# A change to a kernel

A Trainium2 kernel in raw Bass. Each change is traced through the code before it is run; then its result is given, and at the end why.

## The inputs

From the reference program:

~~~python
D_MODEL = 2048
BATCH = 1
SEQ = 256
DEPTH = 1
CTX_LEN = 256
GRID_W = 64
MIX_WIDTH = D_MODEL
MLSTM_HEAD_DIM = 128
MLSTM_HEADS = (MIX_WIDTH // 2) // MLSTM_HEAD_DIM
MLSTM_WIDTH = MLSTM_HEADS * MLSTM_HEAD_DIM
MLSTM_CHUNK = 128
DIFF_V_DIM = 128
DIFF_QK_DIM = DIFF_V_DIM // 2
DIFF_HEADS = (MIX_WIDTH - MLSTM_WIDTH) // DIFF_V_DIM
DIFF_WIDTH = DIFF_HEADS * DIFF_V_DIM
ROPE_FREQS = DIFF_QK_DIM // 4
ROPE_BASE = 10000.0
Q_BLOCK = 128
D_FF = 5632
CONV_W = 3
N_MOD = 6
EPS = 1e-6
OFF_MQ = 0
OFF_MK = MLSTM_WIDTH
OFF_MV = 2 * MLSTM_WIDTH
OFF_MO = 3 * MLSTM_WIDTH
OFF_MG = 4 * MLSTM_WIDTH
OFF_DQ = OFF_MG + 4 * MLSTM_HEADS
OFF_DK = OFF_DQ + DIFF_HEADS * 2 * DIFF_QK_DIM
OFF_DV = OFF_DK + DIFF_HEADS * 2 * DIFF_QK_DIM
IN_COLS = OFF_DV + DIFF_WIDTH
S5_WIDTH = D_MODEL // 4
S5_GROUP = 16
S5_GROUPS = S5_WIDTH // S5_GROUP
S5_STATE = 64
LRU_WIDTH = 3 * D_MODEL // 4
LRU_HEADS = 12
LRU_HEAD_DIM = LRU_WIDTH // LRU_HEADS
CONV_WIDTH = 4
LRU_C = 8.0
MOE_GROUPS = 4
def setup_inputs(seed=0):
    out = dict(first_inputs(seed))
    for name, value in second_inputs(seed + 1).items():
        if name != "x":
            out[name + "_2"] = value
    return out
def setup_inputs(seed=0):
    import zlib
    import numpy as np
    out = dict(_drawn_inputs(seed))
    spreads = {}
    factors = {'conv_qk_b': 19.947,
     'lambda_q1': 200.0,
     'conv_ffn_b': 3.16,
     'norm_mix_w_2': 2.921,
     'b_gate_2': 5.722,
     's5_lam_re_2': 200.0,
     's5_b_re_2': 2.706,
     's5_b_im_2': 2.87,
     's5_c_re_2': 2.853,
     's5_c_im_2': 3.734,
     's5_b_glu_2': 40.933,
     'lru_b_a_2': 26.463,
     'lru_b_x_2': 6.161,
     'b_router_group_2': 39.132,
     'b_router_expert_2': 35.013,
     'norm_final_w_2': 21.508,
     'lambda_q2': 2.678,
     'norm_ffn_w_2': 8.0}
    for name, (base, spread) in spreads.items():
        noise = np.random.default_rng([zlib.crc32(name.encode()), seed]).standard_normal(out[name].shape)
        drawn = base * np.exp(spread * noise) if base else spread * noise
        out[name] = __import__('jax').numpy.asarray(drawn.astype(out[name].dtype))
    for name, factor in factors.items():
        out[name] = (out[name] * factor).astype(out[name].dtype)
    return out
~~~

## The kernel

This version passes the check below. Parts that the changes do not touch are left out, as marked.

~~~python
import math
from contextlib import ExitStack
import numpy as np
import concourse.bass as bass
from concourse import mybir
F32 = mybir.dt.float32
F32R = mybir.dt.float32r
ALU = mybir.AluOpType
ACT = mybir.ActivationFunctionType
AX = mybir.AxisListType
P = 128
D = 2048
KT = D // P
T = 256
TT = T // P
NB = 512
EPS = 1e-6
HEADS = 8
# ... lines 19 to 42 left out
C_ID, C_REV, C_MF, C_MB, C_ROT, C_PAIR, C_IOTA, C_ROW = 0, 128, 256, 384, 512, 640, 642, 658
RANKS = 4
WINDOWS = [[0, 1], [2], [3], [4]]
N_WIN = 5
C_COS, C_SIN, C_PLACE = 664, 920, 1176
N_CONST, N_CONST_ALL = 663, C_PLACE + N_WIN * P
# ... lines 49 to 78 left out
    def __init__(self, name, blocks, slots, dmas=1, stages=("free",), extra=0):
        self.name, self.blocks, self.slots, self.dmas, self.stages = name, blocks, slots, dmas, stages
# ... lines 81 to 101 left out
G = {g.name: g for g in GEMMS}
# ... lines 103 to 116 left out
KB = 1024
TWO_PI = 6.2831845
APPLY = {"h1": 0, "mix": 8, "ffn": 12, "mix2": 16, "lru": 20, "merged": 24}
class Steps:
    def __init__(self, eng, sem):
        self.eng, self.sem, self.n, self.dyn = eng, sem, 0, 0
# ... lines 123 to 126 left out
def program(nc, A):
    ctx = ExitStack()
    base = (nc.sbuf_base + 63) // 64 * 64
    def at(name, shape, off, dt=F32):
        return nc.alloc_sbuf_tensor_at(name, shape, dt, offset=base + off)
    sem_of = {}
    def sem(name):
        if name not in sem_of:
            sem_of[name] = ctx.enter_context(nc.semaphore(name))
        return sem_of[name]
    with ctx:
# ... lines 138 to 140 left out
        A0, B0 = 64 * KB, 128 * KB
# ... lines 142 to 144 left out
        DQ = at("d_q", [P, HEADS, T], A0 + 24 * KB)
        MO = at("m_o", [P, HEADS, T], A0 + 48 * KB)
        QTH = at("q_tanh", [P, 4, T], A0 + 56 * KB)
        MIX = at("mixed", [P, KT, T], A0 + 32 * KB)
        MW = at("m_weights", [P, 2, 4, T], A0)
        MP = at("m_probs", [P, 2, 4, T], A0 + 8 * KB)
        MH = at("m_h", [P, TT, 4, P], A0 + 40 * KB)
        MSQ = at("m_hsq", [P, TT, 4, P], A0 + 44 * KB)
        NUM = at("m_num", [P, 2, TT, 4, P], A0 + 56 * KB)
        DE = at("d_exp", [P, 2, 2, NB], A0)
# ... lines 155 to 165 stand in the diff
        SQW = at("squares_wide", [P, KT, 2, T], A0)
        TMPW = at("h_tmp_wide", [P, 2, 4, T], B0 + 48 * KB)
# ... lines 168 to 180 left out
        GS = at("gates_scan", [HEADS, 3, 2, 2 * T], B0 + 26 * KB)
        WG = at("w_gates", [P, KT, 32], B0 + 38 * KB)
# ... lines 183 to 189 stand in the diff
        DIAGR = at("root_diag", [P, TT, P], B0 + 36 * KB)
        JA = at("sum_junk_a", [P, TT, NB], B0 + 56 * KB)
# ... lines 192 to 241 left out
        TRI = at("triangle", [P, P], A0 + 41 * KB)
# ... lines 243 to 247 left out
        small_at = B0 + 66048
        def small(name, shape, dt=F32):
            nonlocal small_at
            t = at(name, shape, small_at, dt)
# ... lines 252 to 274 stand in the diff
            return COL[:, COL_AT[name][0] + i:COL_AT[name][0] + i + n]
# ... lines 276 to 296 left out
        def to_hi(act, g, i, c):
# ... lines 298 to 301 left out
            act.activation(WHI[:, par, HALVES[0]], RAW[:, r, HALVES[0]], ACT.Copy).then_inc(hi_first, 1)
            wait_slot(act, slot_used, g, i, c, 0)
            act.activation(WHI[:, par, HALVES[1]], RAW[:, r, HALVES[1]], ACT.Copy).then_inc(hi_done, 1)
# ... lines 305 to 352 left out
        def feed(eng, conv, g, stages, steps=None, per=0, beside=None, pre=2, last=None, begin=None, unroll=False):
            n, s = g.blocks, g.slots
            def work(i, b, prev):
                todo = list(stages)
                for q in range(s):
                    if b > 0 or q >= ahead(g):
                        conv(eng, g, i, b * s + q)
                    if beside and (n <= 4 or unroll or b == n - 1):
                        beside(b * s + q)
                    if begin and prev is None:
                        begin(q)
                    if q >= 1 and prev is not None and todo:
                        todo.pop(0)(g, i, prev)
                while prev is not None and todo:
                    todo.pop(0)(g, i, prev)
            work(0, 0, None)
            if n <= 4 or unroll:
                for b in range(1, n):
                    work(0, b, b - 1)
            else:
                n0 = steps.n if steps else 0
                with eng.Fori(0, (n - 2) // 2) as i:
                    if steps:
                        steps.dyn = i * (2 * per)
                    work(i, 1, 0)
                    work(i, 2, 1)
                if steps:
                    assert steps.n == n0 + 2 * per, (g.name, steps.n - n0)
                    steps.dyn, steps.n = 0, n0 + per * (n - 2)
                work(0, n - 1, n - 2)
            if g.next:
                for c in range(min(ahead(g.next), pre)):
                    conv(eng, g.next, 0, c)
            for f in stages[:last]:
                f(g, 0, n - 1)
# ... lines 388 to 391 left out
        def narrow(b, half=0):
# ... lines 393 to 397 left out
        def proj_bank(k):
# ... lines 399 to 405 stand in the diff
        def rows_of(g, b):
# ... lines 407 to 421 left out
        def bank(n, m=NB):
            return PS[:, n * NB:n * NB + m]
        sq_done, ss_done, rec_done, rb_done = sem("sq_done"), sem("ss_done"), sem("rec_done"), sem("rb_done")
        hhi_ready, hlo_ready = sem("hhi_ready"), sem("hlo_ready")
# ... lines 426 to 510 left out
        def _(pool):
            pool.dma_start(COL[:], A["cols"]).then_inc(sem("cols_in"), 16)
            pool.dma_start(CST[:], A["consts"][:, 0:N_CONST]).then_inc(sem("tables_in"), 16)
# ... lines 514 to 518 left out
            pool.dma_start(XIN[:, 1], A["ctxT"].rearrange("p (k t) -> p k t", k=KT)).then_inc(sem("x_in"), 16)
# ... lines 520 to 526 stand in the diff
            pool.dma_start(S5C[:], A["s5_c"].rearrange("p (v k n) -> p v k n", v=2, k=ST_TILES))\
# ... lines 528 to 568 left out
            pool.wait_ge(hlo_ready, APPLY["merged"] + 4)
# ... lines 570 to 572 left out
        def _(act):
# ... lines 574 to 610 left out
            def h1_direct(ch):
                for k in range(4):
                    last = act.activation(H1HI[:, ch, k, :], XIN[:, ch, k, :], ACT.Identity,
                                          scale=SCALES[:, ch, k:k + 1], bias=MODC[:, k, ch:ch + 1])
                last.then_inc(hhi_ready, 1)
            def h1_values(ch):
                s = ch % 2
                act.wait_ge(hlo_ready, ch - 1)
                for j in range(4):
                    k = 4 * (ch // 2) + j
                    last = act.activation(TMPW[:, s, j], XIN[:, s, k, :], ACT.Identity,
                                          scale=SCALES[:, s, k:k + 1], bias=MODC[:, k, s:s + 1])
                last.then_inc(sem("h1_values"), 1)
            def h1_high(ch):
                k4 = slice(4 * (ch // 2), 4 * (ch // 2) + 4)
# ... lines 626 to 636 left out
            def gate_steps(c):
                if c == 4:
                    act.wait_ge(sem("gate_mm"), 1)
                    act.activation(GALL[:], PS[0:4 * HEADS, 6 * NB:7 * NB], ACT.Copy).then_inc(sem("gates_copied"), 1)
                    act.wait_ge(sem("gate_abs"), 1)
                    gabs = GS[:, 0]
                    act.activation(gabs, gabs, ACT.Exp, scale=-1.0).then_inc(sem("gate_ln"), 1)
                    act.wait_ge(sem("gate_ln"), 1)
                    act.activation(gabs, gabs, ACT.Ln, bias=1.0).then_inc(sem("gate_ln"), 1)
                if c == 7:
                    act.wait_ge(sem("gate_em"), 1)
                    em = GROW[:, 2]
                    act.activation(em, em, ACT.Exp, scale=-1.0).then_inc(sem("gate_emt"), 1)
            def conv_in(dst, wide_, col0):
# ... lines 651 to 659 left out
                def s2(g, i, b):
# ... lines 661 to 664 left out
                    act.activation(th, dst[:, 4 * b:4 * b + 4], ACT.Tanh, scale=0.5).then_inc(stage_sem["a2"], 1)
                return [s1, s2]
            def copy_out(dst, wide_, func=ACT.Copy, scale=1.0):
                def s1(g, i, b):
                    wait_block(act, g, i, b)
                    ps = (wide if wide_ else narrow)(g.b0 + b)
                    act.activation(dst(b), ps, func, scale=scale)\
                       .then_inc(stage_sem["free"], 1)
                return [s1]
            feed(act, to_hi, G["mk"], conv_in(MK, True, 8), beside=gate_steps)
            feed(act, to_hi, G["mv"], copy_out(lambda b: MV[:, :, 4 * b:4 * b + 4, 0:128], True))
# ... lines 676 to 682 stand in the diff
                    act.wait_ge(sem("m_pv"), 2 * h + d + 1)
                    ps = bank(6 + d, 258).rearrange("p (u n) -> p u n", u=2)
                    act.activation(NUM[:, d, :, h % 4, :], ps[:, :, 0:128], ACT.Copy)
                    act.activation(STAT[:, 0:16].rearrange("p (d u h) -> p d u h", d=2, u=2)[:, d, :, h % 4],
                                   ps[:, :, 128], ACT.Copy).then_inc(sem("m_num"), 1)
            def m_root(half):
                act.wait_ge(sem("t_var"), half + 1)
                act.activation(STAT[:, 16:24], STAT[:, 16:24], ACT.Sqrt).then_inc(sem("t_root"), 1)
            for h in range(HEADS):
                for d in range(2):
                    act.wait_ge(sem("m_bc"), 2 * h + d + 1)
                    act.wait_ge(sem("m_zero"), 1)
                    if h:
                        act.wait_ge(sem("m_p"), 2 * (h - 1) + d + 1)
# ... lines 697 to 702 left out
                    act.activation(MW[:, d, d, 128 * (1 - d):128 * (1 - d) + 128],
                                   bc[:, 128 * (1 - d):128 * (1 - d) + 128],
                                   ACT.Exp, bias=ACOL[:, d, d, h:h + 1]).then_inc(sem("m_w"), 1)
                if h == 5:
# ... lines 707 to 720 stand in the diff
            def d_copy_t(u):
# ... lines 722 to 724 left out
                act.activation(DPT[:, u % 2].rearrange("p j t -> p (j t)"), bank(4 + u % 2), ACT.Copy)\
# ... lines 726 to 732 stand in the diff
                    d_copy_t(u - 2)
# ... lines 734 to 740 stand in the diff
                act.wait_ge(sem("srow_mm"), 4 * n + c + 1)
                act.activation(SROW[:, c], scale_bank(n, c), ACT.Copy).then_inc(sem("srow"), 1)
            def rows_in(c):
                act.wait_ge(sem("xf_t"), c + 1)
# ... lines 745 to 766 stand in the diff
                    for u in range(TT):
                        last = act.activation(JA[:, u], XT[:, c, u], ACT.Square,
                                              accum_out=STAT[:, 24 + 4 * u + c:25 + 4 * u + c])
                    last.then_inc(sem("xt_sq"), 1)
            def sum_squares(n, ready, st_, row):
                def s1(g, i, b):
# ... lines 773 to 779 left out
                    for u in range(TT):
                        y = halves_of(g.b0 + b, TT)[:, u] if row == 0 and n == 0 else YT[:, b, u]
                        last = act.activation(JA[:, u], y, ACT.Square,
                                              accum_out=STAT[:, row + 4 * u + b:row + 4 * u + b + 1])
# ... lines 784 to 809 left out
                    act.wait_ge(sem("t_var"), 3 + 2 * n + k + 1)
                    act.activation(STAT[:, 40 + 2 * k:42 + 2 * k], STAT[:, 40 + 2 * k:42 + 2 * k], ACT.Sqrt)\
                       .then_inc(sem("t_root"), 1)
# ... lines 813 to 881 left out
            def x_out(g, i, b):
                wait_block(act, g, i, b)
                ps = narrow(g.b0 + b)
                for j in range(4):
                    t = 4 * b + j
                    last = act.activation(XC[:, t], ps[:, j], ACT.Identity, bias=col("lru_conv_b", t),
                                          scale=col("lru_conv_w", 36 + t))
# ... lines 889 to 999 left out
            def x_squares(b):
                if b:
                    act.wait_ge(sem("x_squared"), b)
                for u in range(TT):
# ... lines 1004 to 1007 left out
                    last = act.activation(SQJ[:, u], XTOK[:, u, NB * b:NB * b + NB], ACT.Square,
                                          accum_out=STAT[:, 4 * u + b:4 * u + b + 1])
# ... lines 1010 to 1017 left out
            act.wait_ge(sem("t_var"), 8)
            act.activation(STAT[:, 10:12], STAT[:, 8:10], ACT.Sqrt).then_inc(sem("t_root"), 1)
# ... lines 1020 to 1070 left out
        def _(dve):
# ... lines 1072 to 1083 left out
            def split(b_hi, hi, lo, src):
                for ch in range(4):
                    sl = slice(4 * ch, 4 * ch + 4)
                    dve.wait_ge(hhi_ready, b_hi + ch + 1)
                    dve.tensor_tensor(lo[:, sl], src[:, sl], hi[:, sl].bitcast(F32), ALU.subtract)\
                       .then_inc(hlo_ready, 1)
            def cross_sums(g, i, b):
                dve.wait_ge(sem("xt_in"), b + 1)
# ... lines 1092 to 1095 left out
                for u in range(TT):
                    last = dve.scalar_tensor_tensor(JV[:, u], YT[:, b, u], 1.0, XT[:, b, u], ALU.mult, ALU.mult,
                                                    accum_out=STAT[:, 16 + 4 * u + b:17 + 4 * u + b])
# ... lines 1099 to 1119 left out
            def rows_out(n, g, scale=None):
# ... lines 1121 to 1132 left out
                dve.reciprocal(r1, r1).then_inc(sem("t_var"), 1)
                dve.wait_ge(sem("t_root"), 3 + 2 * n + 1)
# ... lines 1135 to 1140 left out
                dve.reciprocal(r2, r2).then_inc(sem("t_var"), 1)
                x_rows(0)
                dve.wait_ge(sem("t_root"), 3 + 2 * n + 2)
# ... lines 1144 to 1148 left out
                for ch in range(4):
# ... lines 1150 to 1152 left out
                    dve.wait_ge(hhi_ready, at_ + ch + 1)
# ... lines 1154 to 1161 left out
                    last.then_inc(hlo_ready, 1)
            dve.memset(ONES[:], 1.0).then_inc(sem("ones"), 1)
# ... lines 1164 to 1172 left out
            dve.tensor_tensor(c4[:, :, :, 1], C4F[:, 2:4], c4[:, :, :, 0].bitcast(F32), ALU.subtract)\
               .then_inc(sem("c_ready"), 1)
            dve.wait_ge(sem("tables_in"), 64)
            st(dve.tensor_tensor(LAMP[:], LAMV[:, 0:4:2], LAMV[:, 1:4:2], ALU.mult))
# ... lines 1177 to 1183 stand in the diff
               .then_inc(sem("half_b"), 1)
            to_lo(dve, G["mod"], 0, 0)
            to_lo(dve, G["mod"], 0, 1)
            def first_norm(c):
# ... lines 1188 to 1192 left out
                if 0 <= n < 8:
                    s, k4 = n % 2, slice(4 * (n // 2), 4 * (n // 2) + 4)
# ... lines 1195 to 1212 left out
            def h1_low(ch):
                k4 = slice(4 * (ch // 2), 4 * (ch // 2) + 4)
                dve.wait_ge(hhi_ready, ch + 1)
                dve.tensor_tensor(H1LO[:, ch % 2, k4], TMPW[:, ch % 2], H1HI[:, ch % 2, k4].bitcast(F32), ALU.subtract)\
                   .then_inc(hlo_ready, 1)
# ... lines 1218 to 1224 left out
            dve.tensor_tensor(WGL[:], WG[:], WGH[:].bitcast(F32), ALU.subtract).then_inc(sem("wg_lo"), 1)
            for ch in range(2, 6):
                h1_low(ch)
            def gate_steps(c):
# ... lines 1229 to 1242 left out
                if c == 5:
# ... lines 1244 to 1246 left out
                    one = ONES[0:HEADS, 0:1].broadcast_to([HEADS, 2 * T])
# ... lines 1248 to 1309 left out
            dve.scalar_tensor_tensor(SCALES[:, 3], MODC[:, 64:80, 0], 1.0, col("g_pre_ffn", 0, 16), ALU.add, ALU.mult)
# ... lines 1311 to 1316 stand in the diff
            sin2 = ROPE[:, 1].unsqueeze(1).broadcast_to([P, 2, T])
            def rope(r):
                v = DK[:, 2 * r:2 * r + 2, 0, :] if r < 4 else DQ[:, 2 * (r - 4):2 * (r - 4) + 2, :]
# ... lines 1320 to 1331 left out
            ST16 = STAT[:, 0:16]
# ... lines 1333 to 1336 left out
            def m_probs(h):
                for d in range(2):
                    dve.wait_ge(sem("m_w"), 2 * h + d + 1)
                    dve.wait_ge(sem("m_s"), h + 1)
                    if h:
                        dve.wait_ge(sem("m_pv"), 2 * (h - 1) + d + 1)
                    sp_ = PS[:, (h % 2) * 1024:(h % 2) * 1024 + 1024]
# ... lines 1344 to 1371 stand in the diff
                    h = 4 * half + hh
                    at_ = m_transposed(half) + T * hh
                    last = dve.scalar_tensor_tensor(MIX[:, h], PS[:, at_:at_ + T], col("g_mlstm", h), MO[:, h],
                                                    ALU.mult, ALU.mult)
                last.then_inc(sem("mixm_done"), 1)
                dve.wait_ge(sem("mixm_done"), half + 1)
            def d_max(u):
# ... lines 1379 to 1431 stand in the diff
            feed(dve, to_lo, G["wout"], [y_rows, cross_sums], pre=1, last=0)
            last_rows(0, G["wout"])
            rows_out(0, G["wout"])
            def up_stages(part):
# ... lines 1436 to 1675 left out
            def split_mixer(c):
                if c < 4:
                    k4 = slice(4 * ((c + 1) % 4), 4 * ((c + 1) % 4) + 4)
# ... lines 1679 to 1681 left out
            def proj_out(k):
# ... lines 1683 to 1692 left out
                def s2(g, i, b):
                    wait_stage(dve, "free", g, i, b)
                    dve.wait_ge(hlo_ready, APPLY["lru"] + 4)
# ... lines 1696 to 1707 left out
            def split_merged(ch):
                sl = slice(4 * ch, 4 * ch + 4)
                dve.wait_ge(hhi_ready, APPLY["merged"] + ch + 1)
                dve.tensor_tensor(HLO[:, sl], MG[:, sl], HHI[:, sl].bitcast(F32), ALU.subtract).then_inc(hlo_ready, 1)
# ... lines 1712 to 1718 left out
            def x_features(b):
# ... lines 1720 to 1724 left out
            def beside_out2(c):
                if c == 2:
                    dve.wait_ge(sem("router_in"), 32)
                    dve.tensor_tensor(WRN[:], WR[:], col("norm_ffn", 0, KT).unsqueeze(2).broadcast_to([P, KT, 36]), ALU.mult)\
                       .then_inc(sem("wr_n"), 1)
                if c == 3:
                    dve.tensor_scalar(TRI[:], CST[:, C_MF:C_MF + P], 0.0, None, ALU.is_ge).then_inc(sem("tri"), 1)
                if c % 4 == 3 and c > 4:
                    x_features(c // 4 - 1)
            def add_half(g, i, b):
                wait_block(dve, g, i, b)
# ... lines 1736 to 1749 left out
            dve.tensor_scalar(STAT[:, 8:10], STAT[:, 8:10], 1.0 / D, EPS, ALU.mult, ALU.add).then_inc(sem("t_var"), 1)
            dve.wait_ge(sem("t_root"), 8)
# ... lines 1752 to 1763 left out
            def router(c):
                if c == 5:
# ... lines 1766 to 1772 left out
                    dve.tensor_tensor(r(2, 4), gl, r(4, 1).broadcast_to([P, TT, 4]), ALU.subtract).then_inc(sem("r_shift"), 1)
# ... lines 1774 to 1919 left out
        def _(pe):
            pe.sem_inc(slot_used, 2)
            pe.sem_inc(used_first, 2)
            pe.sem_inc(stage_sem["free"], 2)
            ident, rev = CST[:, C_ID:C_ID + P], CST[:, C_REV:C_REV + P]
            def slot(g, i, b, q, products):
                c = b * g.slots + q
                par = (g.m0 + c) % 2
                wait_slot(pe, hi_first, g, i, c, 0)
# ... lines 1929 to 1944 left out
            def by_chunk(n):
                return lambda q: pe.wait_ge(hlo_ready, n + q + 1)
            def by_block(up):
                return lambda q: wait_stage(pe, "d3", up, 0, 2 * q + 1)
            def blocks(g, products, beside=None, ready=None, head=0):
                def one(i, b):
                    pe.wait_ge(stage_sem["free"], mult(i, 2) + (g.base.get("free", 0) + b + 1))
                    w = (g.m0 - G["mk"].m0) // 4 + b
                    if w and (g.extra or g.name == "mq" and b == 0):
                        pe.wait_ge(sem("mod_rest"), w if g.extra else w + 1)
                    for q in range(g.slots):
                        if ready:
                            ready(q)
                        slot(g, i, b, q, products(g, i, b))
                        if beside:
                            beside(b * g.slots + q)
                        if g.extra and q == 1:
                            mod_sums(w, g.base["free"] + b + 2)
                if head:
                    for b in range(head):
                        one(0, b)
                    ready = beside = None
                    with pe.Fori(0, (g.blocks - head) // 2) as i:
                        one(i, head)
                        one(i, head + 1)
                elif g.blocks >= 4 and 2 * g.slots % RING == 0 and not beside:
                    with pe.Fori(0, g.blocks // 2) as i:
                        one(i, 0)
                        one(i, 1)
                else:
                    for b in range(g.blocks):
                        one(0, b)
# ... lines 1977 to 2098 left out
            blocks(G["mk"], weights_still(lambda k: H1HI[:, :, k], lambda k: H1LO[:, :, k], True), gate_rows,
                   ready=lambda q: pe.wait_ge(hlo_ready, 2 * q + 2))
# ... lines 2101 to 2123 left out
            def rotate(r):
# ... lines 2125 to 2131 left out
                pe.matmul(bank(4 + r % 2).rearrange("p (h t) -> p h t", h=2), CST[:, C_ROT:C_ROT + P], v,
                          start=True, stop=True).then_inc(sem("rot"), 1)
            blocks(G["mo"], latent, rotate)
            all_free(pe, G["mo"])
            wait_stage(pe, "d2", G["mq"], 0, 1)
            def idle_products(n, at_, width=NB):
                for _ in range(n):
                    pe.matmul(bank(at_, width), ONES[:], CST[:, 0:width], start=True, stop=True)
            def m_scores(h):
                if h >= 2:
                    pe.wait_ge(sem("m_p"), 2 * (h - 1))
                if h == 7:
                    pe.wait_ge(sem("mixm_done"), 1)
# ... lines 2145 to 2149 left out
                for d in range(2):
                    if h:
# ... lines 2152 to 2163 stand in the diff
                    if h:
                        pe.wait_ge(sem("m_num"), 2 * (h - 1) + d + 1)
# ... lines 2166 to 2171 left out
                    last.then_inc(sem("m_pv"), 1)
            def m_transposes(half):
                pe.wait_ge(sem("m_h"), half + 1)
                for hh in range(4):
                    for u in range(TT):
                        at_ = m_transposed(half) + T * hh + P * u
                        last = pe.transpose(PS[:, at_:at_ + P], MH[:, u, hh], ident)
# ... lines 2179 to 2185 stand in the diff
                    half_ = slice(64 * c, 64 * c + 64)
                    last = pe.matmul(bank(2 * (u % 2) + c).rearrange("p (s t) -> p s t", s=2),
                                     DQ[half_, u // 2, P * (u % 2):P * (u % 2) + P], DK[half_, u // 2],
                                     start=True, stop=True)
                last.then_inc(sem("d_s"), 1)
            m_scores(0)
# ... lines 2192 to 2205 stand in the diff
                    pe.wait_ge(sem("d_tc"), u - 1)
# ... lines 2207 to 2210 left out
            def d_values(u):
                pe.wait_ge(sem("d_tc"), u + 1)
                if u >= 2:
                    pe.wait_ge(sem("d_oc"), u - 1)
# ... lines 2215 to 2230 stand in the diff
                    for j in range(4):
                        at_ = (4 + u) * NB + P * j
                        last = pe.transpose(PS[:, at_:at_ + P], XF[:, 4 * c + j, P * u:P * u + P], ident)
                last.then_inc(sem("xf_t"), 1)
            def scale_rows(n, c):
                if n == 0 and c >= 2:
                    pe.wait_ge(sem("srow"), c - 1)
                if n and c == 2:
                    wait_stage(pe, "free", G["wout"], 0, 2)
                for j in range(4):
                    k = 4 * c + j
                    last = pe.matmul(scale_bank(n, c)[:, P * j:P * j + P], SCALES[:, 2 + 2 * n, k:k + 1].broadcast_to([P, P]), ident,
                                     start=True, stop=True)
                last.then_inc(sem("srow_mm"), 1)
# ... lines 2245 to 2261 stand in the diff
                pe.wait_ge(x_new, 4 * n + ch + 1)
# ... lines 2263 to 2266 left out
                if ch >= 2:
                    pe.wait_ge(hlo_ready, APPLY["ffn" if n == 0 else "mix2"] + ch - 1)
                for j in range(4):
                    for u in range(TT):
# ... lines 2271 to 2277 stand in the diff
                    pe.wait_ge(sem("xt_in"), 4)
                    idle_products(3, 4)
# ... lines 2280 to 2290 left out
            def s5_in(s):
# ... lines 2292 to 2295 left out
                rows = slice(32 * a, 32 * a + 32)
# ... lines 2297 to 2393 left out
            pe.wait_ge(sem("tri"), 1)
# ... lines 2395 to 2553 left out
~~~

## The check

Each version is built for the chip and then run in the instruction-level simulator with its race detector on. The run must end, and the outputs must be finite and agree with the reference within bounds. A version can fail by a data race, a semaphore race, a deadlock, NaN or inf, wrong values, a read of memory that it has not written, or a refusal by the build. The simulator fills memory that was never written with NaN and refuses most reads of bytes that still belong to an earlier tile.

## Change 1, to the kernel above

~~~diff
--- before.py
+++ after.py
@@ -155,11 +155,11 @@
         DPT = at("d_probsT", [P, 2, 4, P], A0 + 8 * KB)
         DP = at("d_probs", [P, 2, NB], A0 + 12 * KB)
         DO = at("d_out", [P, TT, HEADS, P], A0 + 16 * KB)
-        DSQ = at("d_osq", [P, TT, HEADS, P], A0)
+        DSQ = at("d_osq", [P, 2, P], B0 + 12 * KB)
         RT1 = at("rope_1", [P, 2, T], A0 + 56 * KB)
         RT2 = at("rope_2", [P, 2, T], A0 + 58 * KB)
-        HHI = at("h_hi", [P, KT, T], A0, F32R)
-        HLO = at("h_lo", [P, KT, T], A0 + 16 * KB, F32R)
+        HPAIR = at("h_pair", [P, KT, 2, T], A0, F32R)
+        HHI, HLO = HPAIR[:, :, 0], HPAIR[:, :, 1]
         AHI = at("act_hi", [P, KT, T], A0 + 32 * KB, F32R)
         ALO = at("act_lo", [P, KT, T], A0 + 48 * KB, F32R)
         XIN = at("x_in", [P, 2, KT, T], B0)
@@ -183,7 +183,7 @@
         WGH = at("w_gates_hi", [P, KT, 32], B0 + 40 * KB, F32R)
         WGL = at("w_gates_lo", [P, KT, 32], B0 + 42 * KB, F32R)
         X = at("x_res", [P, KT, T], B0)
-        XF = at("x_features", [P, KT, T], A0 + 48 * KB)
+        XF = at("x_features", [P, KT, T], B0 + 16 * KB)
         XT = at("x_rows", [P, 4, TT, NB], B0)
         YT = at("y_rows", [P, 4, TT, NB], B0 + 16 * KB)
         SROW = at("scale_rows", [P, 4, NB], B0 + 48 * KB)
@@ -252,23 +252,27 @@
             small_at += (4 * int(np.prod(shape[1:])) + 31) // 32 * 32
             assert small_at + base <= nc.sbuf_usable_end
             return t
+        CSTR = at("consts_rounded", [P, N_CONST], small_at, F32R)
         CST = small("consts", [P, N_CONST])
         COL = small("cols", [P, N_COLS])
         MODC = small("mod_cols", [P, 96, 2])
         MACC = small("mod_sums", [P, 2, NB])
         RB = at("rstd_b", [P, 2, T], small_at - 4 * KB)
+        NEGMH = at("neg_max_hi", [HEADS, 2, T], small_at - 4 * KB, F32R)
         ROPE = at("rope_tables", [P, 2, T], small_at - 2 * KB)
         CS = small("c_column", [P, KT])
         ONES = small("ones", [P, P])
         SCALES = small("norm_scales", [P, 6, KT])
         LAM = small("lam_small", [P, 8])
         BG = small("b_gates", [HEADS, 4])
+        NEGML = at("neg_max_lo", [HEADS, 2, T], small_at, F32R)
         NEGM = small("neg_max", [HEADS, 2, T])
         ACOL = small("a_cols", [P, 2, 4, HEADS])
         EMT = small("exp_neg_max", [P, 2, TT, HEADS])
         HALF = small("half_biases", [P, 72])
         RBIAS = small("router_bias", [P, 36])
         STAT = small("row_stats", [P, 48])
+        DREC = small("d_reciprocals", [P, 2 * HEADS + 1, 2])
         PS = ctx.enter_context(nc.psum_tensor("acc", [P, 8 * NB], F32))
         block = ctx.enter_context(nc.Block())
         def col(name, i=0, n=1):
@@ -399,7 +403,7 @@
             at_ = 0 if k == 3 else 4 * NB
             return PS[:, at_:at_ + 4 * NB].rearrange("p (j t) -> p j t", j=4)
         def m_transposed(half):
-            return (4 if half else 2) * NB
+            return (0 if half else 2) * NB
         def halves_of(b, nw):
             par = b % 2
             return PS[:, par * 1024:par * 1024 + NB * nw].rearrange("p (w n) -> p w n", w=nw)
@@ -520,7 +524,7 @@
             pool.wait_ge(sem("mod_sums_read"), MOD_REST // 2 + 1)
             pool.dma_start(ROPE[:], A["consts"][:, C_COS:C_SIN + T].rearrange("p (v t) -> p v t", v=2))\
                 .then_inc(sem("rope_in"), 16)
-            pool.wait_ge(sem("mixm_done"), 2)
+            pool.wait_ge(sem("m_pv"), 2 * HEADS)
             pool.dma_start(XF[:], A["xT"].rearrange("p (k t) -> p k t", k=KT)).then_inc(sem("x2_in"), 16)
             pool.wait_ge(hlo_ready, APPLY["mix2"] + 4)
             pool.dma_start(S5B[:], A["s5_b"].rearrange("p (v k n) -> p v k n", v=2, k=4)).then_inc(sem("s5w_in"), 16)
@@ -676,7 +680,7 @@
             feed(act, to_hi, G["dk"], copy_out(lambda b: DK[:, 4 * b:4 * b + 4], True))
             feed(act, to_hi, G["dv"], copy_out(lambda b: DV[:, :, 4 * b:4 * b + 4, :], True))
             feed(act, to_hi, G["mq"], conv_in(MQ, False, 0))
-            feed(act, to_hi, G["dq"], copy_out(lambda b: DQ[:, 4 * b:4 * b + 4], False))
+            feed(act, to_hi, G["dq"], copy_out(lambda b: DQ[:, 4 * b:4 * b + 4], False, scale=0.125))
             feed(act, to_hi, G["mo"], copy_out(lambda b: MO[:, 4 * b:4 * b + 4], False, ACT.Tanh, 0.5))
             def num_copy(h):
                 for d in range(2):
@@ -707,14 +711,13 @@
                     m_root(0)
                 if h:
                     num_copy(h - 1)
-            num_copy(HEADS - 1)
             def d_exp(u):
                 par = u % 2
                 act.wait_ge(sem("d_nm"), u + 1)
                 if u >= 2:
                     act.wait_ge(sem("d_p"), u - 1)
                 for c in range(2):
-                    last = act.activation(DE[:, par, c], bank(2 * par + c), ACT.Exp, scale=0.125,
+                    last = act.activation(DE[:, par, c], bank(2 * par + c), ACT.Exp,
                                           bias=STAT[:, 32 + 8 * par + 2 + c:32 + 8 * par + 3 + c],
                                           accum_out=STAT[:, 32 + 8 * par + 4 + c:32 + 8 * par + 5 + c])
                 last.then_inc(sem("d_e"), 1)
@@ -726,7 +729,8 @@
                    .then_inc(sem("d_tc"), 1)
             def d_copy_o(u):
                 act.wait_ge(sem("d_o"), u + 1)
-                act.activation(DO[:, u % 2, u // 2, :], bank(6 + u % 2, 128), ACT.Copy).then_inc(sem("d_oc"), 1)
+                act.activation(DO[:, u % 2, u // 2, :], bank(6 + u % 2, 128), ACT.Identity, scale=DREC[:, u, 0:1])\
+                   .then_inc(sem("d_oc"), 1)
             U = 2 * HEADS
             for u in range(U + 3):
                 if 2 <= u < U + 2:
@@ -734,7 +738,11 @@
                 if u < U:
                     d_exp(u)
                 if u == 0:
+                    num_copy(HEADS - 1)
+                if u == 8:
                     m_root(1)
+                if u == U - 1:
+                    act.activation(DREC[:, U, 1:2], DREC[:, 0, 0:1], ACT.Sqrt)
                 if u >= 3:
                     d_copy_o(u - 3)
             def scale_rows(n, c):
@@ -745,22 +753,24 @@
                 for u in range(TT):
                     last = act.activation(XT[:, c, u], bank(4 + u), ACT.Copy)
                 last.then_inc(sem("xt_in"), 1)
+            act.wait_ge(sem("t_var"), 3)
+            act.activation(STAT[:, 0:16], STAT[:, 0:16], ACT.Sqrt).then_inc(sem("t_root"), 1)
+            for ch in range(4):
+                if ch < 2:
+                    act.wait_ge(sem("mixm_done"), ch + 1)
+                else:
+                    act.wait_ge(sem("d_ot"), 2)
+                    act.wait_ge(sem("mixd_done"), ch - 1)
+                act.activation(HHI[:, 4 * ch:4 * ch + 4], MIX[:, 4 * ch:4 * ch + 4], ACT.Copy).then_inc(hhi_ready, 1)
             scale_rows(0, 0)
             scale_rows(0, 1)
-            rows_in(0)
-            rows_in(1)
-            act.wait_ge(sem("t_var"), 3)
-            act.activation(STAT[:, 0:16], STAT[:, 0:16], ACT.Sqrt).then_inc(sem("t_root"), 1)
-            scale_rows(0, 2)
-            scale_rows(0, 3)
-            rows_in(2)
-            act.wait_ge(sem("mixd_done"), 1)
-            for ch in range(4):
-                act.activation(HHI[:, 4 * ch:4 * ch + 4], MIX[:, 4 * ch:4 * ch + 4], ACT.Copy).then_inc(hhi_ready, 1)
-            def row_squares(c):
+            def row_squares(slot_):
+                if slot_ == 1:
+                    scale_rows(0, 2)
+                    scale_rows(0, 3)
+                c = slot_ - 1
                 if 0 <= c < 4:
-                    if c == 3:
-                        rows_in(3)
+                    rows_in(c)
                     act.wait_ge(sem("xt_in"), c + 1)
                     if c:
                         act.wait_ge(sem("xt_sq"), c)
@@ -1177,7 +1187,7 @@
             dve.reduce_sum(LAM[:, 0:2], LAMP[:], axis=AX.X).then_inc(sem("lam_sum"), 1)
             dve.wait_ge(sem("lam_exp"), 1)
             st(dve.tensor_tensor(LAM[:, 4:5], LAM[:, 2:3], LAM[:, 3:4], ALU.subtract))
-            dve.tensor_scalar(LAM[:, 5:6], LAM[:, 4:5], 0.2, None, ALU.add)
+            dve.tensor_scalar(LAM[:, 5:6], LAM[:, 4:5], 0.2, -1.0, ALU.add, ALU.mult)
             for dst, name, n in ((0, "b_gate2", 32), (32, "b_glu", 4), (36, "lru_b_a", 12), (48, "lru_b_x", 12)):
                 dve.tensor_scalar(HALF[:, dst:dst + n], col(name, 0, n), 0.5, None, ALU.mult)
             dve.scalar_tensor_tensor(HALF[:, 60:72], col("lru_lambda", 0, 12), -1.0, col("lru_lambda", 0, 12), ALU.mult, ALU.max)\
@@ -1311,6 +1321,10 @@
             for n, chunk, gname in ((2, 2, "g_post_mix"), (4, 5, "g_post_ffn")):
                 last = dve.tensor_tensor(SCALES[:, n], MODC[:, 16 * chunk:16 * chunk + 16, 0], col(gname, 0, 16), ALU.mult)
             st(last)
+            dve.tensor_copy(CSTR[:, C_REV:C_REV + P], CST[:, C_ID:C_ID + P])
+            dve.tensor_copy(CSTR[:, C_MF:C_MF + 2 * P], CST[:, C_MF:C_MF + 2 * P])
+            st(dve.tensor_copy(NEGMH[:], NEGM[:]))
+            dve.tensor_tensor(NEGML[:], NEGM[:], NEGMH[:].bitcast(F32), ALU.subtract).then_inc(sem("rounded"), 1)
             feed(dve, to_lo, G["mq"], conv_edges(MQ, False, 0))
             feed(dve, to_lo, G["dq"], [])
             cos2 = ROPE[:, 0].unsqueeze(1).broadcast_to([P, 2, T])
@@ -1344,28 +1358,35 @@
                     dve.scalar_tensor_tensor(MP[:, d].rearrange("p j t -> p (j t)"), sp_, 0.25 * 128 ** -0.5,
                                              MW[:, d].rearrange("p j t -> p (j t)"), ALU.mult, ALU.mult)\
                        .then_inc(sem("m_p"), 1)
-            def m_norm(half):
-                dve.wait_ge(sem("m_num"), 8 * (half + 1))
-                if half:
-                    dve.wait_ge(sem("m_t"), 1)
-                st(dve.scalar_tensor_tensor(STAT[:, 16:32], ST16, -1.0, ST16, ALU.mult, ALU.max))
+            def m_norm(half, step):
                 den = STAT[:, 16:32].rearrange("p (d u h) -> p d u h", d=2, u=2)
-                st(dve.tensor_tensor(den, den, EMT[:, :, :, 4 * half:4 * half + 4], ALU.max))
-                st(dve.reciprocal(STAT[:, 16:32], STAT[:, 16:32]))
-                for d in range(2):
+                var8 = STAT[:, 16:24]
+                if step == 0:
+                    dve.wait_ge(sem("m_num"), 8 * (half + 1))
+                    st(dve.scalar_tensor_tensor(STAT[:, 16:32], ST16, -1.0, ST16, ALU.mult, ALU.max))
+                    st(dve.tensor_tensor(den, den, EMT[:, :, :, 4 * half:4 * half + 4], ALU.max))
+                    st(dve.reciprocal(STAT[:, 16:32], STAT[:, 16:32]))
+                if step == 1 or step == 2:
+                    if half and step == 1:
+                        dve.wait_ge(sem("m_t"), 1)
+                    d = step - 1
                     last = dve.tensor_tensor((MH, MSQ)[d][:], NUM[:, d],
                                              den[:, d].unsqueeze(3).broadcast_to([P, TT, 4, P]), ALU.mult)
-                st(last)
-                st(dve.tensor_tensor(MH[:], MH[:], MSQ[:], ALU.add))
-                st(dve.tensor_tensor(MSQ[:], MH[:], MH[:], ALU.mult))
-                var8 = STAT[:, 16:24]
-                st(dve.reduce_sum(var8.rearrange("p (u h) -> p u h", u=2), MSQ[:], axis=AX.X))
-                st(dve.tensor_scalar(var8, var8, 4.0 / P, 4.0 * EPS, ALU.mult, ALU.add))
-                dve.reciprocal(var8, var8).then_inc(sem("t_var"), 1)
-                dve.wait_ge(sem("t_root"), half + 1)
-                rs = var8.rearrange("p (u h) -> p u h", u=2).unsqueeze(3).broadcast_to([P, TT, 4, P])
-                dve.tensor_tensor(MH[:], MH[:], rs, ALU.mult).then_inc(sem("m_h"), 1)
-                dve.wait_ge(sem("m_h"), half + 1)
+                    if d:
+                        st(last)
+                if step == 3:
+                    st(dve.tensor_tensor(MH[:], MH[:], MSQ[:], ALU.add))
+                if step == 4:
+                    st(dve.tensor_tensor(MSQ[:], MH[:], MH[:], ALU.mult))
+                if step == 5:
+                    st(dve.reduce_sum(var8.rearrange("p (u h) -> p u h", u=2), MSQ[:], axis=AX.X))
+                    st(dve.tensor_scalar(var8, var8, 4.0 / P, 4.0 * EPS, ALU.mult, ALU.add))
+                    dve.reciprocal(var8, var8).then_inc(sem("t_var"), 1)
+                if step == 6:
+                    dve.wait_ge(sem("t_root"), half + 1)
+                    rs = var8.rearrange("p (u h) -> p u h", u=2).unsqueeze(3).broadcast_to([P, TT, 4, P])
+                    dve.tensor_tensor(MH[:], MH[:], rs, ALU.mult).then_inc(sem("m_h"), 1)
+                    dve.wait_ge(sem("m_h"), half + 1)
             def m_mix(half):
                 dve.wait_ge(sem("m_t"), half + 1)
                 for hh in range(4):
@@ -1379,53 +1400,75 @@
                 par = u % 2
                 dve.wait_ge(sem("d_s"), u + 1)
                 s8 = STAT[:, 32 + 8 * par:40 + 8 * par]
-                st(dve.reduce_max(s8[:, 0:2], PS[:, par * 1024:par * 1024 + 1024].rearrange("p (c k) -> p c k", c=2),
-                                  axis=AX.X))
-                dve.tensor_scalar(s8[:, 2:4], s8[:, 0:2], -0.125, None, ALU.mult).then_inc(sem("d_nm"), 1)
+                dve.reduce_max(s8[:, 2:4], PS[:, par * 1024:par * 1024 + 1024].rearrange("p (c k) -> p c k", c=2),
+                               axis=AX.X, negate=True).then_inc(sem("d_nm"), 1)
             def d_prob(u):
                 par = u % 2
                 s8 = STAT[:, 32 + 8 * par:40 + 8 * par]
                 dve.wait_ge(sem("d_e"), u + 1)
-                st(dve.reciprocal(s8[:, 6:8], s8[:, 4:6]))
-                st(dve.tensor_scalar(s8[:, 7:8], s8[:, 7:8], LAM[:, 5:6], None, ALU.mult))
-                st(dve.tensor_scalar(DE[:, par, 1], DE[:, par, 1], s8[:, 7:8], None, ALU.mult))
+                st(dve.reciprocal(DREC[:, u], s8[:, 4:6]))
+                st(dve.scalar_tensor_tensor(s8[:, 6:7], DREC[:, u, 1:2], s8[:, 4:5], LAM[:, 5:6], ALU.mult, ALU.mult))
                 if u >= 2:
                     dve.wait_ge(sem("d_t"), u - 1)
-                dve.scalar_tensor_tensor(DP[:, par], DE[:, par, 0], s8[:, 6:7], DE[:, par, 1],
-                                         ALU.mult, ALU.subtract).then_inc(sem("d_p"), 1)
+                dve.scalar_tensor_tensor(DP[:, par], DE[:, par, 1], s8[:, 6:7], DE[:, par, 0],
+                                         ALU.mult, ALU.add).then_inc(sem("d_p"), 1)
+            def d_square(u):
+                dve.wait_ge(sem("d_oc"), u + 1)
+                if u >= 2:
+                    dve.wait_ge(sem("d_sq"), u - 1)
+                n = HEADS * (u % 2) + u // 2
+                o = DO[:, u % 2, u // 2, :]
+                dve.scalar_tensor_tensor(DSQ[:, u % 2], o, 1.0, o, ALU.mult, ALU.mult, accum_out=STAT[:, n:n + 1])\
+                   .then_inc(sem("d_sq"), 1)
             for h in range(5):
                 m_probs(h)
-            m_norm(0)
+            for step in range(7):
+                m_norm(0, step)
             m_probs(5)
             m_probs(6)
             m_mix(0)
             m_probs(7)
             U = 2 * HEADS
             d_max(0)
-            m_norm(1)
             d_max(1)
-            m_mix(1)
             dve.wait_ge(sem("m_pv"), 2 * HEADS)
             for u in range(2, U + 2):
                 d_prob(u - 2)
                 dve.wait_ge(sem("d_p"), u - 1)
                 if u < U:
                     d_max(u)
-            dve.wait_ge(sem("d_oc"), U)
-            dve.wait_ge(sem("d_p"), U)
-            st(dve.tensor_tensor(DSQ[:], DO[:], DO[:], ALU.mult))
-            st(dve.reduce_sum(ST16.rearrange("p (u h) -> p u h", u=2), DSQ[:], axis=AX.X))
+                if u >= 4:
+                    d_square(u - 4)
+                if u < 8:
+                    m_norm(1, u - 2)
+                if u == 11:
+                    m_norm(1, 6)
+            m_mix(1)
+            d_square(U - 2)
+            d_square(U - 1)
+            dve.wait_ge(sem("d_sq"), U)
             st(dve.tensor_scalar(ST16, ST16, 1.0 / (P * 0.64), EPS / 0.64, ALU.mult, ALU.add))
             dve.reciprocal(ST16, ST16).then_inc(sem("t_var"), 1)
             dve.wait_ge(sem("t_root"), 3)
             rs = ST16.rearrange("p (u h) -> p u h", u=2).unsqueeze(3).broadcast_to([P, TT, HEADS, P])
-            dve.tensor_tensor(DO[:], DO[:], rs, ALU.mult).then_inc(sem("d_on"), 1)
-            dve.wait_ge(sem("d_ot"), 1)
-            dve.tensor_scalar(MIX[:, 8:16].rearrange("p h t -> p (h t)"), PS[:, 0:2048], col("g_diff"), None, ALU.mult)\
-               .then_inc(sem("mixd_done"), 1)
-            split(APPLY["mix"], HHI, HLO, MIX)
+            for n in range(2):
+                h4 = slice(4 * n, 4 * n + 4)
+                dve.tensor_tensor(DO[:, :, h4], DO[:, :, h4], rs[:, :, h4], ALU.mult).then_inc(sem("d_on"), 1)
+            def mixed_lo(ch):
+                k4 = slice(4 * ch, 4 * ch + 4)
+                dve.wait_ge(hhi_ready, APPLY["mix"] + ch + 1)
+                dve.tensor_tensor(HLO[:, k4], MIX[:, k4], HHI[:, k4].bitcast(F32), ALU.subtract).then_inc(hlo_ready, 1)
+            mixed_lo(0)
+            for n in range(2):
+                dve.wait_ge(sem("d_ot"), n + 1)
+                at_ = (2 + 2 * n) * NB
+                dve.tensor_scalar(MIX[:, 8 + 4 * n:12 + 4 * n].rearrange("p h t -> p (h t)"), PS[:, at_:at_ + 2 * NB],
+                                  col("g_diff"), None, ALU.mult).then_inc(sem("mixd_done"), 1)
+            for ch in range(1, 4):
+                mixed_lo(ch)
             def y_rows(g, i, b):
                 wait_block(dve, g, i, b)
+                dve.wait_ge(sem("xt_in"), 4)
                 dve.wait_ge(sem("srow"), b + 1)
                 dve.tensor_tensor(YT[:, b], halves_of(g.b0 + b, TT), SROW[:, b].unsqueeze(1).broadcast_to([P, TT, NB]),
                                   ALU.mult).then_inc(stage_sem["d1"], 1)
@@ -2152,12 +2195,14 @@
                         pe.wait_ge(sem("m_w"), 2 * (h - 1) + d + 1)
                     if h == 0:
                         pe.wait_ge(sem("roped"), 8)
-                    pe.matmul(bank(4 + d).rearrange("p (r t) -> p r t", r=2),
-                              ident[0:HEADS, h:h + 1].broadcast_to([HEADS, P]),
-                              NEGM[:, d].unsqueeze(1).broadcast_to([HEADS, 2, T]), start=True, stop=False)
-                    mask = CST[:, C_MF + P * d:C_MF + P * d + P].unsqueeze(1).broadcast_to([P, 2, P])
+                        pe.wait_ge(sem("rounded"), 1)
+                    one = CSTR[0:HEADS, C_REV + h:C_REV + h + 1].broadcast_to([HEADS, P])
+                    for n, part in enumerate((NEGMH, NEGML)):
+                        pe.matmul(bank(4 + d).rearrange("p (r t) -> p r t", r=2), one,
+                                  part[:, d].unsqueeze(1).broadcast_to([HEADS, 2, T]), start=n == 0, stop=False)
+                    mask = CSTR[:, C_MF + P * d:C_MF + P * d + P].unsqueeze(1).broadcast_to([P, 2, P])
                     pe.matmul(PS[:, (4 + d) * NB + T:(5 + d) * NB].rearrange("p (r t) -> p r t", r=2),
-                              ident, mask, start=False, stop=True).then_inc(sem("m_bc"), 1)
+                              CSTR[:, C_REV:C_REV + P], mask, start=False, stop=True).then_inc(sem("m_bc"), 1)
             def m_values(h):
                 for d in range(2):
                     pe.wait_ge(sem("m_p"), 2 * h + d + 1)
@@ -2179,7 +2224,7 @@
                 last.then_inc(sem("m_t"), 1)
             U = 2 * HEADS
             def d_scores(u):
-                pe.wait_ge(sem("m_p"), 2 * HEADS)
+                pe.wait_ge(sem("m_p"), 2 * HEADS if u else 2 * HEADS - 2)
                 if u >= 2:
                     pe.wait_ge(sem("d_e"), u - 1)
                 for c in range(2):
@@ -2192,14 +2237,12 @@
             for h in range(HEADS):
                 if h < HEADS - 1:
                     m_scores(h + 1)
+                else:
+                    d_scores(0)
                 m_values(h)
                 if h == 5:
                     m_transposes(0)
-            d_scores(0)
             d_scores(1)
-            pe.wait_ge(sem("m_w"), 2 * HEADS)
-            idle_products(8, 4)
-            m_transposes(1)
             def d_transposes(u):
                 pe.wait_ge(sem("d_p"), u + 1)
                 if u >= 2:
@@ -2215,16 +2258,19 @@
                 for j in range(4):
                     last = pe.matmul(bank(6 + u % 2, P), DPT[:, u % 2, j], DV[:, j, u // 2], start=j == 0, stop=j == 3)
                 last.then_inc(sem("d_o"), 1)
-            pe.wait_ge(sem("mixm_done"), 2)
             for u in range(2, U + 3):
                 if u < U:
                     d_scores(u)
+                if u == U:
+                    pe.wait_ge(sem("d_e"), U - 1)
+                    m_transposes(1)
                 if 2 <= u < U + 2:
                     d_transposes(u - 2)
                 if u >= 3:
                     d_values(u - 3)
             def rows_in(c):
                 pe.wait_ge(sem("x2_in"), 16)
+                pe.wait_ge(sem("mixd_done"), 2)
                 if c:
                     pe.wait_ge(sem("xt_in"), c)
                 for u in range(TT):
@@ -2245,17 +2291,20 @@
             pe.wait_ge(sem("d_oc"), U)
             scale_rows(0, 0)
             scale_rows(0, 1)
-            rows_in(0)
-            rows_in(1)
-            pe.wait_ge(sem("d_on"), 1)
-            for h in range(HEADS):
-                for u in range(TT):
-                    at_ = T * h + P * u
-                    last = pe.transpose(PS[:, at_:at_ + P], DO[:, u, h], ident)
-            last.then_inc(sem("d_ot"), 1)
-            scale_rows(0, 2)
-            scale_rows(0, 3)
-            rows_in(2)
+            for n in range(2):
+                pe.wait_ge(sem("d_on"), n + 1)
+                for h in range(4):
+                    for u in range(TT):
+                        at_ = (2 + 2 * n) * NB + T * h + P * u
+                        last = pe.transpose(PS[:, at_:at_ + P], DO[:, u, 4 * n + h], ident)
+                last.then_inc(sem("d_ot"), 1)
+            pe.wait_ge(sem("mixm_done"), 2)
+            def beside_wout(c):
+                if c == 0:
+                    scale_rows(0, 2)
+                    scale_rows(0, 3)
+                if 1 <= c < 5:
+                    rows_in(c - 1)
             here = weights_still(lambda k: HHI[:, k], lambda k: HLO[:, k], False)
             rows, inner_rows = by_window(HHI, HLO, TT), by_window(AHI, ALO, TT)
             def turn(n, ch):
@@ -2271,7 +2320,7 @@
                         last = pe.matmul(turned(ch)[:, j, P * u:P * u + P], XT[:, ch, u, P * j:P * j + P], DIAGR[:, u],
                                          start=True, stop=True)
                 last.then_inc(sem("turned"), 1)
-            blocks(G["wout"], rows, lambda c: rows_in(3) if c == 0 else None, ready=by_chunk(APPLY["mix"]))
+            blocks(G["wout"], rows, beside_wout, ready=by_chunk(APPLY["mix"]))
             for c in range(4):
                 scale_rows(1, c)
                 if c == 1:
~~~

### Trace

1. Hunks in order.
- `DSQ` shrinks to `[P,2,P]` at B0+12KB. `HHI`/`HLO` become interleaved halves of `HPAIR`, still A0..A0+32KB. `XF` moves to B0+16KB.
- `CSTR` aliases `CST`, `NEGML` aliases `NEGM`, `NEGMH` lies on the first 2 KiB of `MACC`, and `DREC` is new.
- `m_transposed(1)` moves to banks 0-1.
- The pool's XF load waits on `m_pv` 16 instead of `mixm_done` 2.
- ACT: 0.125 moves into the DQ copy, `num_copy(7)` moves into the diff loop and `m_root(1)` from its u=0 to u=8, `d_copy_o` scales by `DREC`, HHI goes by chunk, and `rows_in` moves beside wout.
- DVE: lambda is negated, rounded copies are added, `m_norm` is stepped, `d_max` is negated, `d_prob` is rewritten, `d_square` is added, and the mix is split in halves.
- PE: F32R bias products, an early `d_scores(0)`, a late `m_transposes(1)`, half-wise `d_ot` and `beside_wout`.

2. Does the early `d_scores(0)` hit live scores? It writes banks 0-1. Head 6 used them (`(h % 2) * 1024`), and head 7 has banks 2-3. Its wait is `2 * HEADS - 2` = 14, which head 6's `m_probs` reaches. `d_scores(1)`, on banks 2-3, waits for 16. Closed.

3. Does `d_exp(0)` overwrite `MW` before `m_probs(7)` has read it? `DE` and `MW` both start at A0. `num_copy(7)` used to stand in front. Now `d_exp(0)` waits `d_nm` 1, which `d_max(0)` raises. `d_max(0)` follows `m_probs(7)` on DVE, whose queue is strict FIFO by the Trainium skill's TensorE page. `d_nm` 1 is raised at `d_max(0)`'s completion, which comes after that of `m_probs(7)`, so the reads are behind it. `DP`/`DPT` lie on `MP`; DVE holds `m_pv` 16 before `d_prob(0)`.

4. The removed PE waits `m_w` 16 and `mixm_done` 2 guarded banks 4-5 and 6-7. `d_transposes(0)` writes bank 4 after `d_p` 1, which needs `d_e` 1, which ACT issues after all its `m_w` exps. `d_values(0)` writes bank 6 after `d_tc` 1, and ACT raises that at its u=2, after `num_copy(7)` at u=0. Both guards survive through other semaphores.

5. Deadlock around the moved `num_copy`? ACT at u=0 waits `m_pv` 16. PE issues `d_scores(0)` and then `m_values(7)`, which needs `m_p` 16; DVE runs `m_probs(7)` before `d_max(0)`. No cycle.

6. The diff loop on DVE. At u=4 `d_square(0)` needs `d_oc` 1, raised by ACT at its u=3. That needs PE's `d_values(0)` at u=3, behind `d_scores(3)` (`d_e` 2) and `d_transposes(1)` (`d_p` 2), both already supplied. At u=10 the same offsets give `d_square(6)` on `d_oc` 7. At u=17 `d_square(13)` needs `d_oc` 14; PE reaches `d_values(13)` at u=16, after `m_transposes(1)`, whose `m_h` 2 DVE raised at u=11. Step 6 at u=11 needs `t_root` 2 from ACT's u=8, whose `t_var` 2 comes from step 5 at DVE's u=7. Live.

7. STAT sharing. `d_square` accumulates into columns 0..15, which hold the mLSTM denominators. `m_norm(1, 0)` at u=2 reads them under `st`, and the first accumulation is at u=4. Column n = 8·(u%2)+u//2 matches `"p (u h)"` with eight heads. `s8[:, 2:4]` is rewritten by `d_max(u)` only after `d_prob(u-2)` waited `d_e`. `s8[:, 4:6]` is protected by ACT's `d_p` wait.

8. Values. `LAM[5]` = -(`LAM[4]`+0.2) = -lam. `s8[6]` = r1·s0·LAM, and DP = e1·s8[6]+e0. Scaling by r0 in `d_copy_o` gives e0/s0 - lam·e1/s1. `bias` is -max of scores already scaled by 0.125, so the exponent is the same. `DREC[:, u]` reaches ACT through `d_p`, `d_t`, `d_tc`, `d_o`. The dummy Sqrt reads `DREC[:, 0, 0:1]`, long written, and its output column is unused. The row squares equal the old sum.

9. `m_transposes(1)` writes banks 0-1 at u=16 after `d_e` 15, so u=14, the last user of those banks, is done. `m_mix(1)` reads them, and PE waits `mixm_done` 2 before wout. `d_ot` half 0 uses banks 2-3 and half 1 banks 4-5, both after `d_oc` 16, which covers `d_exp(15)` and every `d_copy_t`.

10. HPAIR overlaps. Chunk 0 covers DE (readers done by `t_var` 3), chunk 1 DPT/DP (PE finished before ACT's `d_o` waits), chunk 2 DO (`d_ot` 2), chunk 3 DQ. MIX heads 8-15 cover MH/MSQ, and `m_mix(1)` waited `m_t` 2. Later stages that alias only half of A0..A0+32KB are left out.

11. XF and YT share B0+16..32KB. `y_rows` now waits `xt_in` 4, hence after the last XF transpose. Is that wait reachable? If wout has four slots, as `by_chunk` suggests, PE's c=4 runs slot 4 and then `rows_in(3)`. ACT and DVE convert chunk 4 before `row_squares(4)` and before DVE's q=1 `y_rows(0)`. PE's `rows_in` waits `mixd_done` 2, so banks 4-5 are free, and hlo 10 already implies it. `scale_rows(0, 2)` at c=0 needs `srow` 1, and ACT ran it beforehand. No cycle.

12. What XF lands on: the declarations of MK, MV, DK and DV are left out. The reserve 66048 = 3·16384+16896 fits the four, and the `m_pv` 16 wait fits MK and MV lying low. DSQ at B0+12KB also follows DVE's `m_pv` 16, and XT chunk 3 follows `mixd_done`.

13. Rounded constants. `CSTR` is written at REV (as identity) and at MF/MB in place; PE reads just those after `rounded` 1. `rev` is bound beside `ident`, and no printed line uses it. `NEGMH` overwrites MACC after the SCALES lines read MODC's chunk 5, the last modulation result. The in-place subtract to `NEGML` follows `st` on the copy. Three products accumulate with one start, and hi+lo keeps NEGM's precision. TRI's `is_ge` test on MF survives rounding.

14. `mixed_lo` raises `hlo_ready` four times, as `split` did, so the APPLY counts hold. DREC adds 160 bytes; the small-area total cannot be formed.

15. No printed line yields a failure. The riskiest access is XF in the low B region, closed for YT by `dve.wait_ge(sem("xt_in"), 4)` and for the old contents by `m_pv` 16. A pass is forecast, with residual doubt over unseen aliases of the interleaved HHI/HLO and of REV.

Verdict before the run: it passes the check (chance of passing: 77 in 100).

### Result

The version read memory that it had not written, or went out of bounds.

~~~text
RuntimeError: Attempt to read data for sbuf tensor consts_157 (id: 114) accessed memory that's potentially conflicting with
  - consts_rounded_156 (line 131, 
~~~

## Trying a fix

The message, cut after `line 131,`, refuses a read through `consts_157`, which is `CST`, because its bytes conflict with `consts_rounded_156`, which is `CSTR`. The change places `CSTR` on `CST` and, before the mq feed, writes columns 128 to 255 and 256 to 511 through it. Those bytes then belong to `CSTR`. Two printed reads still go through `CST`: `idle_products` takes `CST[:, 0:width]`, columns 0 to 511 at the default width, and its call `idle_products(3, 4)` comes later; `TRI` takes `CST[:, C_MF:C_MF + P]` later still. The message does not say which read stopped the run. A repair needs each late read to name the owner. The idle product spans both owners, so it should keep to an unrounded column; `TRI` should read `CSTR`. A separate place for `CSTR` needs 2656 bytes, a total with a left-out `N_COLS`.

~~~diff
--- before.py
+++ after.py
@@ -1772,5 +1772,5 @@
                        .then_inc(sem("wr_n"), 1)
                 if c == 3:
-                    dve.tensor_scalar(TRI[:], CST[:, C_MF:C_MF + P], 0.0, None, ALU.is_ge).then_inc(sem("tri"), 1)
+                    dve.tensor_scalar(TRI[:], CSTR[:, C_MF:C_MF + P].bitcast(F32), 0.0, None, ALU.is_ge).then_inc(sem("tri"), 1)
                 if c % 4 == 3 and c > 4:
                     x_features(c // 4 - 1)
@@ -2180,5 +2180,5 @@
             def idle_products(n, at_, width=NB):
                 for _ in range(n):
-                    pe.matmul(bank(at_, width), ONES[:], CST[:, 0:width], start=True, stop=True)
+                    pe.matmul(bank(at_, width), ONES[:], CST[:, 0:1].broadcast_to([P, width]), start=True, stop=True)
             def m_scores(h):
                 if h >= 2:
~~~

Column 0 of `CST` is never written through `CSTR`, and the idle product's values are only required to be finite. `TRI` now reads the mask through its last writer, with the sign test unchanged. No count, semaphore or allocation moves. The remaining risks are a left-out read of `rev` or of a mask through `CST`, a refusal of the in-place copy itself, and later aliases of `HPAIR` that this stop hid. A pass is more likely than not. Chance of passing: 72 in 100.

The patched version passed the check.

The pass confirms that renaming the owner for `TRI` and narrowing the idle read are together enough for the check; neither hunk was run alone, and the patched version was not run on a chip. The patch quiets the check: `TRI` gets the same bytes, and the idle products' results were never meant for anything. It gives up only their varied operand, now one repeated column. A column of `ONES` would be another place to read.

## Why change 1 failed

The deciding rule comes from the check's text: most reads of bytes that still belong to another tile are refused, even where the values are right. By the code, a chip would not be harmed by these reads: the idle results are meant for nothing, and the sign test gets the same rounded values under either name. That is not run. Before the change, no printed line wrote those columns under a second name.

The trace in hindsight. Step 13 fell short at "TRI's `is_ge` test on MF survives rounding". It judged the values and the semaphore, but not the name through which the bytes were read. It held the `TRI` read, which the patched version renames, in hand and closed it on arithmetic.

No step visited the surviving `idle_products`. The change removes only one `idle_products(8, 4)` call; the call `idle_products(3, 4)` stands in the printed kernel, right after the lines of the last hunk. Comparing its column range with the written one would have shown a read through `CST` of bytes last written through `CSTR`; whether this read or that of `TRI` stopped the run, the message does not say. So step 15's "No printed line yields a failure" was false, and the access it named as the riskiest, XF, was not the one refused.

Step 3's conclusion stands: the ordering there rests on `d_max(0)` raising `d_nm` behind `m_probs(7)`, and the patched version keeps those lines.

To carry over. When a change writes part of a constant buffer through a second name at the same offset, list every later read under the old name, warm-up products included, and compare column ranges with the written ones; correct values do not satisfy an ownership check.
